# A change to a kernel

A Trainium2 kernel in raw Bass. Each change is traced through the code before it is run; then its result is given, and at the end why.

## The inputs

From the reference program:

~~~python
D_MODEL = 1024
BATCH = 1
SEQ = 128
DEPTH = 2
DEC_BATCH = 1
DEC_SEQ = 512
PAST_LEN = 128
GRID_W = 64
HEAD_DIM = 64
N_GROUPS = 4
GROUP_WIDTH = D_MODEL // N_GROUPS
N_HEADS = GROUP_WIDTH // HEAD_DIM
D_FF = ((8 * D_MODEL // 3 + 255) // 256) * 256
N_MOD = 9
GLA_RANK = 16
GLA_TAU = 16.0
CHUNK = 64
Q_BLOCK = 128
NA_KH = 8
NA_KW = 16
NA_QC = 16
NA_KCB = NA_QC + NA_KW
ROPE_BASE = 10000.0
EPS = 1e-6
SPLIT_SIZES = (GROUP_WIDTH,) * 4 + (2 * GLA_RANK,) + (GROUP_WIDTH,) * 3 + (GROUP_WIDTH,) * 4 + (2 * N_HEADS, 2 * N_HEADS) + (GROUP_WIDTH,) * 4
N_IN = sum(SPLIT_SIZES)
SPLIT_POINTS = tuple(int(s) for s in np.cumsum(SPLIT_SIZES)[:-1])
kernel_name = 'hybrid_diffusion_step'
~~~

The reference program's inputs, by name, type and shape:

~~~text
x_prompt: float32 [1, 128, 1024]
x_sample: float32 [1, 512, 1024]
cache_na_k: float32 [1, 2, 4, 128, 64]
cache_na_v: float32 [1, 2, 4, 128, 64]
state_gla: float32 [1, 2, 2, 4, 64, 64]
state_mlstm_C: float32 [1, 2, 2, 4, 64, 64]
state_mlstm_n: float32 [1, 2, 2, 4, 64]
state_mlstm_m: float32 [1, 2, 2, 4]
state_ret: float32 [1, 2, 2, 4, 64, 64]
c: float32 [1, 1024]
c_ctx: float32 [1024]
w_mod: float32 [2, 1024, 9216]
b_mod: float32 [2, 9216]
norm_w: float32 [2, 6, 1024]
ffn_w1: float32 [2, 2, 1024, 2816]
ffn_w3: float32 [2, 2, 1024, 2816]
ffn_w2: float32 [2, 2, 2816, 1024]
w_in: float32 [2, 1024, 3888]
w_out: float32 [2, 1024, 1024]
gla_w_a2: float32 [2, 2, 16, 256]
gla_b_a: float32 [2, 2, 256]
gla_norm_w: float32 [2, 64]
na_rpb: float32 [2, 4, 15, 31]
mlstm_b_i: float32 [2, 2, 4]
mlstm_b_f: float32 [2, 2, 4]
ret_decay: float32 [2, 2, 4]
ret_norm_w: float32 [2, 64]
~~~

## The kernel

This version passes the check below. Parts that the changes do not touch are left out, as marked.

~~~python
import concourse.bass as bass
from concourse import mybir
from contextlib import ExitStack
FP = mybir.dt.float32
FR = mybir.dt.float32r
ALU = mybir.AluOpType
ACT = mybir.ActivationFunctionType
AXX = mybir.AxisListType.X
P = 128
DM = 1024
KT = DM // P
SEQ, DEC = 128, 512
NTOK = SEQ + DEC
NT = NTOK // P
HALF = NTOK // 2
DEPTH = 2
FF = 2816
FT = FF // P
HD = 64
NH = 4
GW = NH * HD
EPS = 1e-6
BANK = 512
# ... lines 24 to 31 left out
ROWS, GRID_W, WIN = DEC // 64, 64, 16
# ... lines 33 to 63 left out
AFTER = {p[0]: i + 1 for i, p in enumerate(PIECES) if p[0] is not None}
# ... lines 65 to 70 left out
for _name, _w in (("ident", P), ("ones", P), ("rope", NT * 2 * HD), ("namask", HD), ("causal", 2 * P),
                  ("anti", 2 * P), ("block", P), ("blockn", SW), ("diff", 2 * P), ("posrow", 2 * P),
                  ("poscol", 2), ("carry", NTOK), ("pick", 2)):
# ... lines 74 to 78 left out
for _name, _w in (("bmod", 9 * KT), ("normw", 6 * KT), ("ba", 4), ("gb", 1), ("m0", 1), ("rd", 12),
                  ("gnw", HD), ("rnw", HD), ("kc", 2 * P), ("vc", GW)):
# ... lines 81 to 83 left out
def build(nc, I, O):
    ctx = ExitStack()
    with ctx:
# ... lines 87 to 93 left out
        x_flat = sb("xT", KT * NTOK)[:, :]
        xT = x_flat.rearrange("p (k n) -> p k n", k=KT)
        spill = nc.dram_tensor("spill", (P, KT, NTOK), FP, kind="Internal").ap()
# ... lines 97 to 103 left out
        rstd = sb("rstd", NTOK)
# ... lines 105 to 107 left out
        h2 = split_sb("h2", KT * NTOK)[:, :, :].rearrange("p s (k n) -> p s k n", k=KT)
# ... lines 109 to 114 left out
        a2 = nc.alloc_sbuf_tensor_at("hidden", [P, 2, GF_T * NTOK], FR, offset=arena_at)[:, :, :]\
            .rearrange("p s (k n) -> p s k n", k=GF_T)
        ps = ctx.enter_context(nc.psum_tensor("ps", [P, 8 * BANK], FP))
# ... lines 118 to 123 left out
        def area(a, w):
            return arena[:, a:a + w]
        def tiles(ap, n):
            return ap.rearrange("p (t n) -> p t n", t=n)
        sqb = area(2 * GF_T * NTOK, NTOK)
        mrow = area(2 * GF_T * NTOK + NTOK, 256)
        yT = tiles(area(ARENA_W - KT * NTOK, KT * NTOK), KT)
        FM = tiles(area(0, 2560), 4)
        Vc = area(2560, 1300).rearrange("p (t h w) -> p t h w", t=NT, h=NH)
        ktC = [area(3864 + 1280 * z, 1280) for z in range(2)]
        Oc = area(6424, 1280)
        CT = area(7704, 1300).rearrange("p (t h w) -> p t h w", t=NT, h=NH)
        WL = [area(9004 + 512 * i, 512).rearrange("p (a f i) -> p a f i", a=2, f=2) for i in (0, 1)]
        GY = area(10028, NTOK)
        GT = area(10668, 160).rearrange("p (t a r) -> p t a r", t=NT, a=4)
        Asb = [area(10832 + 512 * i, 512).rearrange("p (a f i) -> p a f i", a=2, f=2) for i in (0, 1)]
        Tst = area(11856, 1300).rearrange("p (t f w) -> p t f w", t=NT, f=2)
        Sin = area(13156, 1300).rearrange("p (t f w) -> p t f w", t=NT, f=2)
        wa2 = area(14456, 4 * P)
        cat = [tiles(area(15616 + 1280 * i, 1280), 2) for i in range(3)]
        OT = tiles(area(19456, 1280), NT)
        OTh = area(19456, 1280).rearrange("p (a e) -> p a e", e=HD)
        GX = rstd[:, :]
        GM, GF, GK = area(7704, NTOK), area(8344, NTOK), area(9004, NTOK)
        FMa = tiles(x_flat[:, 0:2560], 4)
        Va, Ga = x_flat[:, 2560:3840], x_flat[:, 3840:5120]
        QA = [area(16896, 1280), area(6424, 1280)]
        KA = [area(18176, 1280), area(7704, 1280)]
        ktA = area(5144, 1280)
        RQK = tiles(area(0, 2560), NT)
        Vd, Gd = area(2560, 1280), area(3864, 1280)
        rot = [area(9004 + 512 * i, 512) for i in (0, 1)]
        Dm = area(18176, 1024).rearrange("p (z a f i) -> p z a f i", z=2, a=2, f=2)
        qdec = area(10288, 512).rearrange("p (z f i) -> p z f i", z=2, f=2)
        FMd = tiles(x_flat[:, 0:2560], 4)
        ktD = x_flat[:, 2560:3840]
        QD = tiles(x_flat[:, 3840:5120], 2)
        qk2 = nc.alloc_sbuf_tensor_at("na_qk", [P, 2, 4 * NTOK], FR, offset=arena_at + 4 * 5144)[:, :, :]\
            .rearrange("p s (f n) -> p s f n", f=4)
        kc2 = nc.alloc_sbuf_tensor_at("na_kc", [P, 2, 2 * P], FR, offset=arena_at + 4 * 14456)[:, :, :]\
            .rearrange("p s (f n) -> p s f n", f=2)
        knew = tiles(area(10288, 2 * P), 2)
# ... lines 166 to 172 stand in the diff
        anti = C("anti").rearrange("p (z i) -> p z i", z=2)
        once = lambda name: ctx.enter_context(nc.semaphore(name))
        cond_loaded, const_loaded, x_loaded = once("cond_loaded"), once("const_loaded"), once("x_loaded")
        rpb_loaded = sem("rpb_loaded")
        wa2_loaded = sem("wa2_loaded")
        first_loaded = [sem(f"first{i}_loaded") for i in range(SLOTS)]
        loaded = [sem(f"slot{i}_loaded") for i in range(SLOTS)]
        pool_hi = sem("pool_hi")
        split_done = sem("split_done")
        mrow_ready = sem("mrow_ready")
        mtr_done = sem("mtr_done")
        turn_begun = sem("turn_begun")
        split_begun = sem("split_begun")
        a_hi = sem("a_hi")
        a_lo = sem("a_lo")
        acc_add = sem("acc_add")
        y_scaled = sem("y_scaled")
        y_norm = sem("y_norm")
# ... lines 191 to 253 left out
        na_s = sem("na_s")
        na_read = sem("na_read")
# ... lines 256 to 259 left out
        na_ptc = sem("na_ptc")
        na_o = sem("na_o")
        na_oc = sem("na_oc")
# ... lines 263 to 271 left out
        use = lambda n: 16 * ((n if n < MOD_U else n - MOD_U) // SLOTS + 1)
# ... lines 273 to 277 left out
        HEADS = [(h // 2, h % 2) for h in range(NH)]
# ... lines 279 to 304 left out
        with nc.Fori(0, DEPTH) as l:
            with nc.Block() as block:
# ... lines 307 to 358 left out
                def _(pool):
                    def split(n, words, i=0, du=2):
# ... lines 361 to 371 left out
                        for q in range(PARTS):
                            at = slice(q * step, (q + 1) * step)
                            nc.gpsimd.tensor_scalar(w[:, 0, at], src[:, at], 1.0, 1.0, ALU.mult, ALU.mult)\
                                .then_inc(pool_hi, 1)
                        for q in range(PARTS):
                            at = slice(q * step, (q + 1) * step)
# ... lines 378 to 404 left out
                def _(pe):
                    mm = pe.matmul
# ... lines 407 to 411 left out
                    def three_pass(out, w, x, first, last):
                        mm(out, w[0], x[0], start=first, stop=False)
                        mm(out, w[0], x[1], start=False, stop=False)
                        return mm(out, w[1], x[0], start=False, stop=last)
                    def mod(n, i=0, du=2):
                        pe.wait_ge(arrival(n), i * (8 * du) + use(n))
                        pe.wait_ge(unit_evac, i * du + (whole(n) + 1))
                        w = tiles(slot_ap(n, SLOT_W), KT)
                        for k in range(KT):
                            strip = slice(k % 4 * 32, k % 4 * 32 + 2)
                            last = mm(ps[strip, half(n):half(n) + 256], cond[:, k, :], w[:, k, :],
                                      start=k < 4, stop=k >= 4)
                        last.then_inc(unit_done, 1)
                    def mod_turn(n, q, i=0):
                        pe.wait_ge(mrow_ready, i + (q + 1))
                        pe.sem_inc(turn_begun, 1)
                        for m in range(2):
                            c = half(n) + BANK + 2 * m
                            last = mm(ps[:, c:c + 2], mrow[:, m * P:(m + 1) * P], C("pick"), start=True, stop=True)
                        last.then_inc(mtr_done, 1)
                    def sums(v, n=None):
                        if n:
                            pe.wait_ge(unit_evac, EV(n - 1))
                        if v and v % 2 == 0:
                            for k in range(KT):
                                pe.wait_ge(sq_ready, KT * v + k + 1)
                                for a in range(2):
                                    last = mm(ps[:, (2 + a) * BANK:(2 + a) * BANK + HALF], ones, yT[:, k, a * HALF:(a + 1) * HALF],
                                              start=k == 0, stop=k == KT - 1)
                        else:
                            pe.wait_ge(acc_add, KT * ((v + 1) // 2 + 1))
                            for a in range(2):
                                last = mm(ps[:, (2 + a) * BANK:(2 + a) * BANK + HALF], ones, rstd[:, a * HALF:(a + 1) * HALF],
# ... lines 445 to 448 left out
                    def feature_major(base, w, x, cols=P, between=None, need=None):
                        nk = w.shape[2]
                        for a in range(2):
                            for k in range(nk):
                                if need and a == 0:
                                    need(k)
                                last = three_pass(ps[0:cols, base + a * BANK:base + a * BANK + HALF],
# ... lines 456 to 461 left out
                    def first_products(s, base, blocks):
                        for k in range(KT):
                            pe.wait_ge(h_ready, KT * s + k + 1)
                            for b, w in enumerate(blocks):
                                for a in range(2):
                                    c = base + (2 * b + a) * BANK
                                    last = three_pass(ps[0:w.shape[3], c:c + HALF], (w[:, 0, k, :], w[:, 1, k, :]),
# ... lines 469 to 527 left out
                    def dense(count):
                        for _ in range(count):
                            p = next(line)
                            n, kind, i, j = PIECES[p]
                            if p >= 2 and BY_DVE[p - 2]:
                                pe.wait_ge(dense_dve, N_DVE[p - 2])
                            elif p >= 2:
                                pe.wait_ge(dense_act, N_ACT[p - 2])
                            if kind == "pre":
                                last = mm(ps[:, BANK_OF(p):BANK_OF(p) + HALF], wa2[64:96, i * P:(i + 1) * P],
                                          GX[64:96, j * HALF:(j + 1) * HALF], start=True, stop=True)
                                last.then_inc(dense_done, 1)
                                continue
                            pe.wait_ge(split_done, SD(n))
                            nk = 6 if n >= U_O1 else KT
                            w = split_ap(n, nk * 256).rearrange("p s (k c) -> p s k c", k=nk)
                            if kind == "feat":
                                for k in range(nk):
                                    last = three_pass(ps[:, BANK_OF(p):BANK_OF(p) + HALF],
                                                      [w[:, v, k, i * P:(i + 1) * P] for v in range(2)],
                                                      [h2[:, v, k, j * HALF:(j + 1) * HALF] for v in range(2)],
                                                      k == 0, k == nk - 1)
                            else:
                                for t in range(i, i + j):
                                    c = BANK_OF(p) + (t - i) * GW
                                    for k in range(KT):
                                        last = three_pass(ps[:, c:c + GW],
                                                          [h2[:, v, k, t * P:(t + 1) * P] for v in range(2)],
                                                          [w[:, v, k, :] for v in range(2)], k == 0, k == KT - 1)
                            last.then_inc(dense_done, 1)
                    def tr(col, src, rows=P):
                        return pe.transpose(ps[:, col:col + rows], src, ident[0:rows, 0:rows])
# ... lines 560 to 566 left out
                    def scan_group(g, z, k2, q2, qi, kt, v, vw):
                        fill = FILL[g, z]
                        for t in range(NT):
                            if t >= 2:
                                pe.wait_ge(t_done, R(g, z, t - 2))
                            for f in range(2):
                                c = (4 + t % 2) * BANK + f * 2 * vw
                                last = mm(ps[:, c:c + 2 * vw], kt[:, t, f * P:(f + 1) * P],
                                          v[:, t, 2 * f * vw:2 * (f + 1) * vw], start=True, stop=True)
                            last.then_inc(u_done, 1)
                        dense(fill[1])
                        def scores(t):
# ... lines 579 to 583 left out
                            if g == G_C:
                                for f, a in HEADS:
                                    row = z * NH + 2 * f + a
                                    c = b + a * BANK + GW + f * P
                                    mm(ps[:, c:c + P], ident[:, row:row + 1].to_broadcast([P, P]),
                                       GY[:, t * P:(t + 1) * P], start=True, stop=True)
                            for f, a in HEADS:
                                rows = slice(a * HD, (a + 1) * HD)
                                c = b + a * BANK + f * P
                                last = mm(ps[:, c:c + P], k2[rows, f, t * P:(t + 1) * P],
                                          q2[rows, f, t * P:(t + 1) * P], start=True, stop=True)
                            last.then_inc(p_done, 1)
                        def output(t):
# ... lines 597 to 607 left out
                            for h, (f, a) in enumerate(HEADS):
                                last = mm(ps[:, o + h * vw:o + (h + 1) * vw], Asb[t % 2][:, a, f, :],
                                          v[:, t, h * vw:(h + 1) * vw], start=h == 0, stop=own,
                                          skip_group_check=True)
                            if t:
                                for f in range(2):
                                    c = o + f * P if g != G_C else (2 * (t % 2) + f) * BANK + GW
                                    s = (Tst if g == G_A else Sin)[:, t, f, 0:2 * vw]
                                    last = mm(ps[:, c:c + 2 * vw], qi[:, f, t * P:(t + 1) * P], s,
# ... lines 617 to 619 left out
                        for t in range(NT):
                            if t + 1 < NT:
                                scores(t + 1)
                            dense(fill[2 + t])
# ... lines 624 to 644 left out
                    dense(11)
# ... lines 646 to 649 left out
                    dense(3)
                    pe.wait_ge(gate_exp, 1)
                    for t in range(NT):
                        for a, rows in enumerate((GX, GF, GM, GK)):
                            tr((t * 4 + a) * 8, rows[0:8, t * P:(t + 1) * P], 8)
                    for z in range(2):
                        for f in range(2):
                            c = BANK + (z * 2 + f) * NT
                            for a in range(2):
                                row = z * NH + 2 * f + a
                                last = mm(ps[a * HD:(a + 1) * HD, c:c + NT],
# ... lines 661 to 663 left out
                    for z in range(2):
                        if z == 0:
                            dense(FILL[G_C, z][0])
                            pe.wait_ge(kt_ready, 2)
                        else:
                            pe.wait_ge(wa2_loaded, 16)
                            dense(FILL[G_C, z][0])
                            pe.wait_ge(ot_done, R(G_C, 0, NT - 1))
                        scan_group(G_C, z, FM[:, 2:4, :], FM[:, 0:2, :], FM[:, 0:2, :], tiles(ktC[z], NT),
                                   Vc.rearrange("p t h w -> p t (h w)"), HD + 1)
                    dense(1)
                    pe.wait_ge(ot_done, R(G_C, 1, NT - 1))
                    concat(1)
                    dense(1)
                    for z in range(2):
                        if z:
                            dense(1)
# ... lines 681 to 684 left out
                        ten_turns(lambda i: tiles(KA[z], 2)[:, i % 2, i // 2 * P:(i // 2 + 1) * P],
                                  akt_done, akt_ready, 3 * z)
                        dense(FILL[G_A, z][0])
                        pe.wait_ge(akt_ready, 3 * z + 3)
                        scan_group(G_A, z, tiles(KA[z], 2), tiles(QA[z], 2), tiles(QA[z], 2),
                                   tiles(ktA, NT), tiles(Va, NT), HD)
                    dense(2)
                    pe.wait_ge(ot_done, R(G_A, 1, NT - 1))
                    concat(2)
                    pe.wait_ge(rot_ready, 1)
                    pe.wait_ge(cat_done, 6)
                    for t in range(NT):
                        if t >= 2:
                            pe.wait_ge(rt_evac, t - 1)
                        for f in range(4):
                            last = tr((2 + t % 2) * BANK + f * P, RQK[:, t, f * P:(f + 1) * P])
                        last.then_inc(rt_done, 1)
                    pe.wait_ge(rt_evac, NT)
                    for z in range(2):
                        if z:
                            pe.wait_ge(ot_done, R(G_D, 0, NT - 1))
                        dense(FILL[G_D, z][0])
                        pe.wait_ge(kt_ready, 2 + z + 1)
                        scan_group(G_D, z, FMd[:, 2:4, :], FMd[:, 0:2, :], QD, tiles(ktD, NT), tiles(Vd, NT), HD)
                    dense(3)
                    pe.wait_ge(ot_done, R(G_D, 1, NT - 1))
# ... lines 711 to 734 stand in the diff
                            pe.wait_ge(na_ptc, b)
# ... lines 736 to 770 stand in the diff
                    w = split_ap(U_O2, SLOT_W).rearrange("p s (k c) -> p s k c", k=2)
                    for m in range(KT):
                        if m >= 4:
                            pe.wait_ge(y_sum, m - 3)
                        for a in range(2):
                            c = (2 * (m % 4) + a) * BANK
                            for k in range(2):
                                last = three_pass(ps[:, c:c + HALF],
                                                  [w[:, v, k, m * P:(m + 1) * P] for v in range(2)],
                                                  [h2[:, v, 6 + k, a * HALF:(a + 1) * HALF] for v in range(2)],
                                                  k == 0, k == 1)
                        last.then_inc(dense_done, 1)
                    pe.wait_ge(y_sum, KT)
                    sums(3, U_FFN[2])
                    sums(4, U_FFN[2])
                    ffn(2, 1)
                    sums(5, U_ALL)
                @block.scalar
                def _(act):
                    def fn(out, in_, f, **kw):
                        return act.activation(out, in_, f, **kw)
                    def ln_exp():
                        act.preload_act_table_set("natural_log_exp_and_others")
                    def norm(v, n0):
                        for k in range(KT):
# ... lines 796 to 808 left out
                            if v % 2:
# ... lines 810 to 812 left out
                                for c, cols in enumerate((slice(0, SEQ), slice(SEQ, NTOK))):
                                    last = fn(yT[:, k, cols], yT[:, k, cols], ACT.Copy,
# ... lines 815 to 821 left out
                    def modulate(s):
                        for k in range(KT):
                            act.wait_ge(hmul_ready, KT * s + k + 1)
                            for c, cols in enumerate((slice(0, SEQ), slice(SEQ, NTOK))):
# ... lines 826 to 828 left out
                    def ffn(s, j):
                        def one(n, i2, f, count, per):
# ... lines 831 to 834 left out
                            fn(f, rstd[:, :], ACT.Copy).then_inc(a_hi, 1)
# ... lines 836 to 839 left out
                        for grp in range(2):
# ... lines 841 to 843 left out
                            if s == 0:
                                with act.Fori(0, GF_T) as i:
                                    one(n + 1, i, hi[:, bass.ds(i * NTOK, NTOK)], c, 1)
                            else:
                                with act.Fori(0, GF_T // 2) as i:
                                    for u in range(2):
                                        one(n + u, i, hi[:, bass.ds(i * (2 * NTOK) + u * NTOK, NTOK)], c + u, 2)
                                one(n + GF_T - 1, 0, a2[:, 0, GF_T - 1, :], c + GF_T - 1, 0)
                    tail = iter(range(len(PIECES)))
                    def drain(count):
                        for _ in range(count):
# ... lines 855 to 857 left out
                            cols = slice(j * HALF, (j + 1) * HALF)
                            src = ps[:, BANK_OF(p):BANK_OF(p) + (HALF if kind != "tok" else j * GW)]
                            if kind == "pre":
                                z, f = i // 2, i % 2
                                b = W("ba")[:, i:i + 1]
                                fn(tiles(KA[z], 2)[:, f, cols], src, ACT.Abs, bias=b)
                                last = fn(tiles(QA[z], 2)[:, f, cols], src, ACT.Identity, bias=b)
                            elif kind == "tok":
                                dst = {U_C + 2: None, U_C + 3: Oc, U_A: Va, U_A + 3: Ga, U_D: RQK[:, :, 0:GW],
                                       U_D + 1: RQK[:, :, GW:2 * GW], U_D + 2: Vd, U_D + 3: Gd, U_B + 2: Vn}[n]
                                if n == U_C + 2:
                                    last = fn(Vc[:, i:i + j, :, 0:HD],
                                              src.rearrange("p (t h e) -> p t h e", t=j, h=NH), ACT.Copy)
                                else:
                                    if len(dst.shape) == 2:
                                        dst = tiles(dst, NT)
                                    last = fn(dst[:, i:i + j, :], tiles(src, j), ACT.Copy,
                                              scale=QSCALE if n == U_D else 1.0)
                            elif n in (U_B, U_B + 1):
                                f = 2 * (n - U_B) + i
                                if n == U_B + 1 and j == 0:
                                    act.wait_ge(qd_ready, 2)
                                    fn(knew[:, i, :], src[:, 0:P], ACT.Copy)
                                fn(qk2[:, 0, f, cols], src, ACT.Copy, scale=QSCALE if n == U_B else 1.0)\
                                    .then_inc(dense_hi, 1)
                                continue
                            else:
# ... lines 885 to 888 left out
                                last = fn(dst, src, ACT.Copy, scale=QSCALE if n in (U_C, U_A + 1) else 1.0)
                            last.then_inc(dense_act, 1)
                    def ten_copies(dst, turned, copied, n):
                        for g, (a, w) in enumerate(((0, 512), (512, 512), (1024, 256))):
                            act.wait_ge(turned, n + g + 1)
                            b = (2 + g % 2) * BANK
                            fn(dst[:, a:a + w], ps[:, b:b + w], ACT.Copy).then_inc(copied, 1)
                    def softplus(buf, n):
                        act.drain()
                        fn(buf, buf, ACT.Exp, scale=-1.0)
                        act.drain()
                        return fn(buf, buf, ACT.Ln, bias=1.0)
                    def head_rstd(c):
                        ln_exp()
                        act.wait_ge(nrm_in, c)
                        fn(small[:, 64:84], small[:, 64:84], ACT.Ln, scale=1.0 / HD, bias=eps)
                        act.drain()
                        fn(small[:, 64:84], small[:, 64:84], ACT.Exp, scale=-0.5).then_inc(nrm_out, 1)
                    def concat(c):
                        ten_copies(cat[c - 1].rearrange("p k n -> p (k n)"), cat_t, cat_done, 3 * (c - 1))
                    def cat_upper(k):
# ... lines 910 to 916 stand in the diff
                        if Z(g, z) > 1:
                            act.wait_ge(o_done, R(g, z, -1))
                        src = I["st_c"][l, z] if g == G_C else I["st_ad"][l, 0 if g == G_A else 1, z]
                        act.dma_start(Sin[:, order(z)[0], :, 0:w], src).then_inc(init_loaded, 16)
                    def state_out(g, z):
                        w = SW if g == G_C else P
                        act.wait_ge(t_done, R(g, z, 0))
                        act.dma_start((O["mc"], O["gla"], O["ret"])[g][l, z], Tst[:, 0, :, 0:w]).then_inc(st_out, 16)
                    def decays(z):
                        act.wait_ge(ad_ready, z + 1)
                        d = small[:, DEC_AT[z]:DEC_AT[z] + 30]
                        fn(QA[z], KA[z], ACT.Exp, scale=1.0 / TAU)
                        fn(KA[z], KA[z], ACT.Exp, scale=-1.0 / TAU)
                        fn(d, d, ACT.Exp, scale=1.0 / TAU).then_inc(ae_ready, 1)
                    eps = small[:, 255:256]
                    act.wait_ge(x_loaded, 16)
                    act.wait_ge(const_loaded, 16)
# ... lines 934 to 948 left out
                    act.dma_start(O["mm"][l], small[0:8, 0:1]).then_inc(m_out, 16)
# ... lines 950 to 955 left out
                    fn(GT.rearrange("p t a r -> p (t a r)"), ps[:, 0:160], ACT.Copy)
                    fn(small[:, 24:44], ps[:, BANK:BANK + 20], ACT.Copy).then_inc(gate_cols, 1)
# ... lines 958 to 985 left out
                    for z in range(2):
# ... lines 987 to 998 left out
                        else:
                            act.wait_ge(lg_ready, 2)
                            for zz in range(2):
                                for h, (f, a) in enumerate(HEADS):
# ... lines 1003 to 1019 left out
                    for t in range(NT):
                        act.wait_ge(rt_done, t + 1)
                        b = (2 + t % 2) * BANK
                        fn(FMd[:, :, t * P:(t + 1) * P], tiles(ps[:, b:b + BANK], 4), ACT.Copy).then_inc(rt_evac, 1)
# ... lines 1024 to 1031 left out
                    fn(Gd, Gd, ACT.Silu).then_inc(act_gate, 1)
                    drain(1)
                    head_rstd(2)
                    drain(2)
                    act.dma_start(rpb, I["rpb"][l]).then_inc(rpb_loaded, 16)
                    act.wait_ge(spilled, 16)
                    act.dma_start(xT, spill).then_inc(reloaded, 16)
                    act.dma_start(O["nak"][l], knew).then_inc(na_out, 16)
                    act.dma_start(O["nav"][l], Vn[:, 0, :]).then_inc(na_out, 16)
                    for k in range(4):
                        cat_upper(k)
                    concat(3)
                    for k in (4, 5):
                        cat_upper(k)
                    ln_exp()
                    def probs(b):
                        n = P if b < NH else NTOK
                        act.wait_ge(na_max, b + 1)
# ... lines 1050 to 1063 stand in the diff
                        turned(b)
                        if b + 2 < NT * NH:
                            probs(b + 2)
                        if b >= NH:
                            drain(1)
                    cat_upper(6)
                    cat_upper(7)
                    act.wait_ge(na_out, 32)
                    norm(3, 0)
                    norm(4, 0)
                    modulate(2)
                    ffn(2, 1)
                    norm(5, U_ALL - KT)
                @block.vector
                def _(dve):
                    V = nc.vector
                    dve.sem_inc(unit_evac, 2)
                    dve.sem_inc(a_lo, 1)
# ... lines 1082 to 1086 left out
                    normw = tiles(W("normw"), 6)
# ... lines 1088 to 1090 left out
                    def mod_cols(n, q, i1=0):
                        dve.wait_ge(mtr_done, i1 + (q + 1))
                        m = i1 * 2 + 2 * q
                        V.tensor_tensor(modS[:, bass.ds(m, 2), :], tiles(ps[:, half(n) + BANK:half(n) + BANK + 4], 2),
# ... lines 1095 to 1115 left out
                    def norm_step(s, k):
                        parts = tuple(enumerate((slice(0, SEQ), slice(SEQ, NTOK))))
# ... lines 1118 to 1145 left out
                    def ffn(s, j):
# ... lines 1147 to 1162 left out
                        y0 = ARENA_W - KT * NTOK
                        for grp in range(2):
# ... lines 1165 to 1167 left out
                            if s == 0:
                                mod_rows(n, 0)
                                with dve.Fori(0, GF_T) as i:
                                    mod_cols(n, q, i)
                                    one(n + 1, i, bass.ds(i * NTOK, NTOK), c, 1)
# ... lines 1173 to 1175 left out
                            else:
                                with dve.Fori(0, GF_T // 2) as i:
                                    for u in range(2):
                                        one(n + u, i, bass.ds(i * (2 * NTOK) + u * NTOK, NTOK), c + u, 2)
                                one(n + GF_T - 1, 0, slice((GF_T - 1) * NTOK, GF_T * NTOK), c + GF_T - 1, 0)
# ... lines 1181 to 1185 left out
                            with dve.Fori(0, KT // 2 - 1) as i:
                                for u in range(2):
                                    down(n + 2 + u, i, arena[:, bass.ds(i * (2 * NTOK) + (y0 + (2 + u) * NTOK), NTOK)],
# ... lines 1189 to 1193 left out
                    def lows(count):
                        for _ in range(count):
# ... lines 1196 to 1198 left out
                            cols = slice(j * HALF, (j + 1) * HALF)
                            dve.wait_ge(dense_hi, N_DVE[p])
                            V.scalar_tensor_tensor(qk2[:, 1, f, cols], ps[:, BANK_OF(p):BANK_OF(p) + HALF],
                                                   QSCALE if n == U_B else 1.0, qk2[:, 0, f, cols].bitcast(FP),
                                                   ALU.mult, ALU.subtract).then_inc(dense_dve, 1)
                    def scan_group(g, z, bmask, decay, between=None):
                        def attention(t):
# ... lines 1206 to 1213 left out
                            if g == G_C:
                                for f, a in HEADS:
# ... lines 1216 to 1229 left out
                        def output(t):
                            dve.wait_ge(o_done, R(g, z, t))
                            o = (4 + t % 2) * BANK
                            if g == G_C:
                                out = tiles(ps[:, o:o + 2 * SW], NH)
                                if t == 0:
                                    V.tensor_copy(CT[:, t], out).then_inc(ot_done, 1)
                                else:
                                    b = 2 * (t % 2) * BANK
                                    inter = tiles(ps[:, b:b + 2 * BANK], 2)[:, :, GW:GW + SW]
# ... lines 1240 to 1246 left out
                            elif z == 0:
                                V.tensor_copy(OT[:, t, :], ps[:, o:o + GW]).then_inc(ot_done, 1)
                            else:
                                V.tensor_tensor(OT[:, t, :], OT[:, t, :], ps[:, o:o + GW], ALU.add)\
# ... lines 1251 to 1254 left out
                        for t in range(NT):
                            dve.wait_ge(u_done, R(g, z, t))
                            c = (4 + t % 2) * BANK
                            u = tiles(ps[:, c:c + 2 * w], 2)
# ... lines 1259 to 1293 left out
                    def cat_lower(k):
                        dve.wait_ge(cat_hi, k + 1)
                        V.tensor_tensor(h2[:, 1, k, :], cat[k // 2][:, k % 2, :], h2[:, 0, k, :].bitcast(FP),
# ... lines 1297 to 1320 left out
                    Tq = area(11856, 1280).rearrange("p (a e) -> p a e", e=HD)
# ... lines 1322 to 1357 left out
                    V.memset(area(2560, 1300), 1.0)
# ... lines 1359 to 1369 left out
                    for z, rows in ((1, slice(0, 8)), (0, slice(0, 4))):
                        for cols, init in (((0, SEQ), 0.0), ((SEQ, NTOK), m0[rows, :])):
                            s = slice(*cols) if z == 0 else slice(cols[1] - 1, cols[0] - 1 if cols[0] else None, -1)
                            V.tensor_tensor_scan(out=GM[rows, s], data0=GY[rows, s], data1=GX[rows, s], initial=init,
                                                 op0=ALU.add, op1=ALU.max)
                        s = slice(None) if z == 0 else slice(None, None, -1)
                        V.tensor_tensor_scan(out=GF[rows, s], data0=carry[rows, :], data1=GY[rows, s], initial=0.0,
# ... lines 1377 to 1392 left out
                    V.tensor_tensor(tiles(GF[0:8, :], NT), tiles(GY[0:8, :], NT),
                                    mprev.unsqueeze(2).to_broadcast([8, NT, P]), ALU.add)
                    V.tensor_tensor(tiles(GK[0:8, :], NT), tiles(GX[0:8, :], NT),
# ... lines 1396 to 1398 left out
                    keys = ps[:, 2 * BANK:2 * BANK + 1280].rearrange("p (t h e) -> p t h e", t=NT, h=NH)
                    for z in range(2):
                        V.tensor_tensor(ktC[z].rearrange("p (t h e) -> p t h e", t=NT, h=NH), keys,
                                        GT[:, :, 3, z * NH:(z + 1) * NH].unsqueeze(3).to_broadcast([P, NT, NH, HD]),
                                        ALU.mult).then_inc(kt_ready, 1)
                    def log_decay(z, part):
                        s = slice(None) if z == 0 else slice(None, None, -1)
# ... lines 1406 to 1408 left out
                        elif part in (1, 2):
                            dve.drain()
                            V.tensor_tensor_scan(out=tiles(QA[z], 2)[:, part - 1, s], data0=carry,
                                                 data1=tiles(KA[z], 2)[:, part - 1, s], initial=0.0,
                                                 op0=ALU.mult, op1=ALU.add)
                        else:
                            dve.drain()
                            b3 = tiles(QA[z], 2 * NT)
                            mid, end = (b3[:, :, 63], b3[:, :, P - 1]) if z == 0 else (b3[:, :, 64], b3[:, :, 0])
                            V.tensor_tensor(tiles(KA[z], 2 * NT), b3, mid.unsqueeze(2).to_broadcast([P, 2 * NT, P]),
# ... lines 1419 to 1423 left out
                    for z in range(2):
# ... lines 1425 to 1430 left out
                        dt = tiles(d, NT)
# ... lines 1432 to 1447 left out
                    V.tensor_tensor(OT, OT, tiles(Oc, NT), ALU.mult).then_inc(fin_ready, 1)
# ... lines 1449 to 1451 left out
                    def rotate(t):
                        if t == 0:
                            dve.wait_ge(dense_act, N_ACT[AFTER[U_D + 1] - 1])
                        x8 = tiles(RQK[:, t, :], 2 * NH)
                        x5 = RQK[:, t, :].rearrange("p (h a b e) -> p h a b e", h=2 * NH, a=2, b=2)
# ... lines 1457 to 1464 left out
                        last = V.tensor_tensor(RQK[:, t, :], RQK[:, t, :], rot[t % 2], ALU.add)
# ... lines 1466 to 1489 left out
                    kc = tiles(W("kc"), 2)
                    dve.wait_ge(dec_ready, 1)
                    for z in range(2):
                        if z:
                            dve.wait_ge(o_done, R(G_D, 0, NT - 1))
                        V.tensor_tensor(ktD.rearrange("p (t h e) -> p t h e", t=NT, h=NH),
                                        RQK[:, :, GW:2 * GW].rearrange("p t (h e) -> p t h e", h=NH),
# ... lines 1497 to 1502 left out
                        V.tensor_tensor(QD.rearrange("p f (t i) -> p f t i", t=NT),
                                        FMd[:, 0:2, :].rearrange("p f (t i) -> p f t i", t=NT),
                                        qdec[:, z].unsqueeze(2).to_broadcast([P, 2, NT, P]), ALU.mult)\
                            .then_inc(qd_ready, 1)
                        scan_group(G_D, z, C("block"), lambda f, t: small[:, 168 + 2 * z + f:169 + 2 * z + f],
                                   lambda t: lows(1) if t else None)
                    V.tensor_copy(kc2[:, 0], kc)
                    dve.drain()
                    V.tensor_tensor(kc2[:, 1], kc, kc2[:, 0].bitcast(FP), ALU.subtract)
                    head_norm(2, W("rnw"), Gd, True)
                    for k in range(4):
                        cat_lower(k)
                    dve.drain()
                    def na_in(b):
                        t, h = b // NH, b % NH
                        c = (h % 2) * BANK
                        s = SB[b % 2]
# ... lines 1520 to 1532 stand in the diff
                                        negate=True).then_inc(na_max, 1)
                    def na_norm(b):
                        sb, n = SB[b % 2], P if b < NH else NTOK
                        dve.wait_ge(na_e, b + 1)
                        V.reciprocal(small[:, 220 + b:221 + b], small[:, 200 + b:201 + b])
# ... lines 1538 to 1559 stand in the diff
                            r3 = rpb.rearrange("p (m c) -> p m c", c=HD)
                            V.tensor_tensor(r3, r3, C("namask").unsqueeze(1).to_broadcast([P, 14 * NH, HD]), ALU.add)
                            dve.drain()
                    cat_lower(6)
                    cat_lower(7)
                    for m in range(KT):
                        dve.wait_ge(dense_done, len(PIECES) + m + 1)
                        V.tensor_tensor(halves(yT[:, m, :]), halves(yT[:, m, :]), acc(2 * (m % 4) * BANK), ALU.add)\
                            .then_inc(y_sum, 1)
                        if m >= 2:
                            add_square(3, m - 2)
                    for k in (KT - 2, KT - 1):
                        add_square(3, k)
                    dve.wait_ge(reloaded, 16)
                    norm_out(1)
                    norm_in(2)
                    ffn(2, 1)
                    norm_out(2)
# ... lines 1578 to 1586 left out
def constants():
# ... lines 1588 to 1590 left out
        at, w = CONSTS[name]
# ... lines 1592 to 1595 left out
    tok = np.arange(DEC)
# ... lines 1597 to 1615 left out
    put("carry", np.broadcast_to(np.arange(NTOK) % P != 0, (P, NTOK)))
    return c
def lay_out(v):
    import numpy as np
    f = np.float32
    def blocks(w, cols):
        n = w.shape[-1] // cols
# ... lines 1623 to 1626 left out
    d["x"] = np.ascontiguousarray(x.T.reshape(KT, P, NTOK).transpose(1, 0, 2))
# ... lines 1628 to 1634 left out
    sizes = [GW] * 4 + [32] + [GW] * 7 + [8, 8] + [GW] * 4
    at = np.concatenate([[0], np.cumsum(sizes)])
# ... lines 1637 to 1644 left out
    wo = v["w_out"].reshape(DEPTH, 4, GW, DM)[:, [2, 0, 3, 1]].reshape(DEPTH, KT, P, DM)
# ... lines 1646 to 1666 left out
    part("vc")[:] = v["cache_na_v"][0].transpose(0, 2, 1, 3).reshape(DEPTH, P, GW)
# ... lines 1668 to 1670 left out
    for h in range(NH):
        fa, a = h // 2, h % 2
        rows, cols = slice(a * HD, (a + 1) * HD), slice(a * HD, (a + 1) * HD)
        st[:, 0, :, rows, fa, cols] = v["state_gla"][0, :, :, h]
        st[:, 1, :, rows, fa, cols] = v["state_ret"][0, :, :, h]
        sc[:, :, rows, fa, a * (HD + 1):a * (HD + 1) + HD] = v["state_mlstm_C"][0, :, :, h]
        sc[:, :, rows, fa, a * (HD + 1) + HD] = v["state_mlstm_n"][0, :, :, h]
# ... lines 1678 to 1683 left out
OUTS = {"y": (P, KT, NTOK), "nak": (DEPTH, P, 2, P), "nav": (DEPTH, P, GW), "gla": (DEPTH, 2, P, 2, P),
        "ret": (DEPTH, 2, P, 2, P), "mc": (DEPTH, 2, P, 2, SW), "mm": (DEPTH, 8, 1)}
def kernel(**inputs):
# ... lines 1687 to 1691 left out
    I = {k: nc.dram_tensor("in_" + k, a.shape, FP, kind="ExternalInput").ap() for k, a in arrays.items()}
# ... lines 1693 to 1696 left out
    y = o["y"].transpose(2, 1, 0).reshape(NTOK, DM)
# ... lines 1698 to 1702 left out
    mm = o["mm"][:, :, 0].reshape(1, DEPTH, 2, NH)
    return (np.ascontiguousarray(y[:SEQ])[None], np.ascontiguousarray(y[SEQ:])[None],
            np.ascontiguousarray(nak), np.ascontiguousarray(nav),
            heads(o["gla"], HD, 0, HD), heads(o["mc"], HD + 1, 0, HD), heads(o["mc"], HD + 1, HD, HD + 1)[..., 0],
            np.ascontiguousarray(mm), heads(o["ret"], HD, 0, HD))
~~~

## The check

Each version is built for the chip and then run in the instruction-level simulator with its race detector on. The run must end, and the outputs must be finite and agree with the reference within bounds. A version can fail by a data race, a semaphore race, a deadlock, NaN or inf, wrong values, a read of memory that it has not written, or a refusal by the build. The simulator fills memory that was never written with NaN and refuses most reads of bytes that still belong to an earlier tile.

## Change 1, to the kernel above

~~~diff
--- before.py
+++ after.py
@@ -166,7 +166,7 @@
         Vn = RQK[:, :, 0:GW]
         SB = [area(2560 + NTOK * i, NTOK) for i in (0, 1)]
         cat.append(tiles(area(3864, 1280), 2))
-        PT = area(14968, NTOK)
+        PT = [tiles(area(14968, NTOK), NT), RQK[:, :, GW:GW + P]]
         rpb = area(10832, NH * 14 * HD)
         ident, ones = C("ident"), C("ones")
         causal = C("causal").rearrange("p (z i) -> p z i", z=2)
@@ -711,24 +711,27 @@
                     concat(3)
                     vc = W("vc")
                     vb = Vn
-                    def na_scores(b):
-                        t, h = b // NH, b % NH
-                        f, a = HEADS[h]
-                        if b >= 2:
-                            pe.wait_ge(na_read, b - 1)
-                        if b >= 3:
-                            pe.wait_ge(na_oc, b - 2)
-                        rows = slice(a * HD, (a + 1) * HD)
-                        c = a * BANK
-                        q = [qk2[rows, p, f, t * P:(t + 1) * P] for p in range(2)]
-                        def keys(c, k):
-                            return three_pass(ps[:, c:c + k[0].shape[-1]], q, k, True, True)
+                    def na_scores(pair):
+                        t, f = pair // 2, pair % 2
+                        if pair:
+                            pe.wait_ge(na_read, 2 * pair)
+                        if pair >= 2:
+                            pe.wait_ge(na_oc, pair - 1)
+                        def keys(columns, source, k):
+                            for i, j in ((0, 0), (0, 1), (1, 0)):
+                                for a in range(2):
+                                    rows = slice(a * HD, (a + 1) * HD)
+                                    c = columns[a]
+                                    last = mm(ps[:, c:c + k.stop - k.start], qk2[rows, i, f, t * P:(t + 1) * P],
+                                              source[rows, j, k], start=(i, j) == (0, 0), stop=i == 1)
+                                    if (i == 1) and (t == 0 or source is not key):
+                                        last.then_inc(na_s, 1)
+                        key = qk2[:, :, 2 + f, :]
                         if t == 0:
-                            last = keys(c, [qk2[rows, p, 2 + f, 0:P] for p in range(2)])
+                            keys((0, BANK), key, slice(0, P))
                         else:
-                            keys(c, [qk2[rows, p, 2 + f, P:NTOK] for p in range(2)])
-                            last = keys((4 + a) * BANK, [kc2[rows, p, f, :] for p in range(2)])
-                        last.then_inc(na_s, 1)
+                            keys((0, BANK), key, slice(P, NTOK))
+                            keys((4 * BANK, 5 * BANK), kc2[:, :, f, :], slice(0, P))
                     def na_turn(b):
                         pe.wait_ge(na_n, b + 1)
                         if b:
@@ -736,35 +739,38 @@
                         for j in range(1 if b < NH else NT):
                             last = tr(2 * BANK + j * P, SB[b % 2][:, j * P:(j + 1) * P])
                         last.then_inc(na_pt, 1)
-                    def na_values(b):
-                        t, h = b // NH, b % NH
+                    def na_values(pair):
+                        t, f = pair // 2, pair % 2
                         n = 1 if t == 0 else NT
-                        pe.wait_ge(na_ptc, b + 1)
-                        if b >= 2:
-                            pe.wait_ge(na_oc, b - 1)
-                        if b + 1 < NT * NH:
-                            pe.wait_ge(na_read, b + 2)
-                        o = (5 - b % 2) * BANK + GW
-                        rows = slice(h % 2 * HD, (h % 2 + 1) * HD)
+                        pe.wait_ge(na_ptc, 2 * pair + 2)
+                        if pair:
+                            pe.wait_ge(na_oc, pair)
+                        if pair + 1 < NT * 2:
+                            pe.wait_ge(na_read, 2 * pair + 4)
                         for j in range(n):
                             v = vb[:, 0, :] if t == 0 else vb[:, 1 + j, :] if j < NT - 1 else vc
-                            last = mm(ps[rows, o:o + P], v[:, h * HD:(h + 1) * HD], PT[:, j * P:(j + 1) * P],
-                                      start=j == 0, stop=j == n - 1)
-                        last.then_inc(na_o, 1)
+                            for a in range(2):
+                                h = 2 * f + a
+                                last = mm(ps[a * HD:(a + 1) * HD, 5 * BANK + GW:5 * BANK + GW + P], v[:, h * HD:(h + 1) * HD],
+                                          PT[a][:, j, :], start=j == 0, stop=j == n - 1)
+                                if j == n - 1:
+                                    last.then_inc(na_o, 1)
                     pe.wait_ge(dense_dve, N_DVE[-1])
                     na_scores(0)
-                    na_scores(1)
                     pe.wait_ge(dense_act, N_ACT[AFTER[U_B + 2] - 1])
                     pe.wait_ge(cat_done, 9)
-                    for b in range(NT * NH):
-                        na_turn(b)
-                        if b + 2 < NT * NH:
-                            na_scores(b + 2)
-                        if b == NH:
+                    for pair in range(NT * 2):
+                        na_turn(2 * pair)
+                        if pair + 1 < NT * 2:
+                            na_scores(pair + 1)
+                        if pair == 2:
                             pe.wait_ge(cat_split, 6)
-                        if b >= NH:
+                        if pair >= 2:
                             dense(1)
-                        na_values(b)
+                        na_turn(2 * pair + 1)
+                        if pair >= 2:
+                            dense(1)
+                        na_values(pair)
                     pe.wait_ge(split_done, SD(U_O2))
                     pe.wait_ge(cat_split, KT)
                     pe.wait_ge(dense_act, N_ACT[-1])
@@ -910,7 +916,7 @@
                         if k < 6:
                             act.wait_ge(cat_done, 3 * (k // 2 + 1))
                         else:
-                            act.wait_ge(na_oc, NT * NH)
+                            act.wait_ge(na_oc, NT * 2)
                         fn(h2[:, 0, k, :], cat[k // 2][:, k % 2, :], ACT.Copy).then_inc(cat_hi, 1)
                     def state_in(g, z):
                         w = SW if g == G_C else P
@@ -1050,14 +1056,11 @@
                         fn(SB[b % 2][:, 0:n], SB[b % 2][:, 0:n], ACT.Exp, bias=small[:, 176 + b:177 + b],
                            accum_out=small[:, 200 + b:201 + b]).then_inc(na_e, 1)
                     def turned(b):
-                        n = P if b < NH else NTOK
+                        n = 1 if b < NH else NT
                         act.wait_ge(na_pt, b + 1)
-                        if b:
-                            act.wait_ge(na_o, b)
-                        for a in range(0, n, BANK):
-                            w = min(BANK, n - a)
-                            last = fn(PT[:, a:a + w], ps[:, 2 * BANK + a:2 * BANK + a + w], ACT.Copy)
-                        last.then_inc(na_ptc, 1)
+                        if b >= 2:
+                            act.wait_ge(na_o, 2 * (b // 2))
+                        fn(PT[b % 2][:, 0:n, :], tiles(ps[:, 2 * BANK:2 * BANK + n * P], n), ACT.Copy).then_inc(na_ptc, 1)
                     probs(0)
                     probs(1)
                     for b in range(NT * NH):
@@ -1520,13 +1523,14 @@
                         dve.wait_ge(na_s, b + 1)
                         if b >= 2:
                             dve.wait_ge(na_pt, b - 1)
+                        d = (4 + h % 2) * BANK
                         if t == 0:
                             V.tensor_copy(s[:, 0:P], ps[:, c:c + P]).then_inc(na_read, 1)
                             n = P
                         else:
                             m = (h * 14 + 6 - 2 * (t - 1)) * HD
                             V.tensor_tensor(s[:, 0:DEC], ps[:, c:c + DEC], rpb[:, m:m + DEC], ALU.add)
-                            V.tensor_copy(s[:, DEC:NTOK], ps[:, c + 4 * BANK:c + 4 * BANK + P]).then_inc(na_read, 1)
+                            V.tensor_copy(s[:, DEC:NTOK], ps[:, d:d + P]).then_inc(na_read, 1)
                             n = NTOK
                         dve.drain()
                         V.tensor_reduce(out=small[:, 176 + b:177 + b], in_=s[:, 0:n], op=ALU.max, axis=AXX,
@@ -1538,22 +1542,21 @@
                         dve.drain()
                         V.tensor_scalar(sb[:, 0:n], sb[:, 0:n], small[:, 220 + b:221 + b], None, ALU.mult)\
                             .then_inc(na_n, 1)
-                    def na_outp(b):
-                        t, h = b // NH, b % NH
-                        rows = slice(h % 2 * HD, (h % 2 + 1) * HD)
-                        dve.wait_ge(na_o, b + 1)
-                        o = (5 - b % 2) * BANK + GW
-                        V.tensor_copy(cat[3][rows, h // 2, t * P:(t + 1) * P], ps[rows, o:o + P]).then_inc(na_oc, 1)
+                    def na_outp(pair):
+                        t, f = pair // 2, pair % 2
+                        dve.wait_ge(na_o, 2 * pair + 2)
+                        V.tensor_copy(cat[3][:, f, t * P:(t + 1) * P], ps[:, 5 * BANK + GW:5 * BANK + GW + P]).then_inc(na_oc, 1)
                     na_in(0)
                     na_in(1)
                     na_norm(0)
-                    for b in range(NT * NH):
-                        if b + 1 < NT * NH:
-                            na_norm(b + 1)
-                        if b + 2 < NT * NH:
-                            na_in(b + 2)
-                        na_outp(b)
-                        if b == 1:
+                    for pair in range(NT * 2):
+                        na_norm(2 * pair + 1)
+                        if pair + 1 < NT * 2:
+                            na_in(2 * pair + 2)
+                            na_in(2 * pair + 3)
+                            na_norm(2 * pair + 2)
+                        na_outp(pair)
+                        if pair == 0:
                             cat_lower(4)
                             cat_lower(5)
                             dve.wait_ge(rpb_loaded, 16)
~~~

### Trace

1. Inventory, in diff order.
- `PT` becomes two buffers: area 14968..15608, and `RQK[:, :, GW:GW + P]`.
- `na_scores` takes a pair of heads. It writes banks 0/1 and 4/5, waits on `na_read` and `na_oc`, and increments `na_s` twice.
- `na_values` takes a pair. Both heads go to bank 5, columns 256..383, on partitions 0-63 and 64-127, with two `na_o` increments.
- The PE loop runs 10 pairs, with `dense(1)` twice per pair from pair 2.
- `cat_upper` waits for `na_oc` 10.
- `turned` writes `PT[b % 2]` with one ACT copy and waits on `na_o`.
- `na_in` reads the cached scores at `d`.
- `na_outp` copies all 128 partitions and increments `na_oc` once per pair. The DVE loop runs over pairs.

2. Does `PT[1]` overlap live data? `RQK = tiles(area(0, 2560), NT)` has 512 columns per t. `Vn` is 0:256 and `PT[1]` is 256:384 of each. `SB` starts at 2560, `cat[3]` at 3864 and `qk2` at 5144. The old contents of 256:512 are the retention keys. PE transposed them before `rt_evac`, and DVE last read them for `ktD`, ahead of `na_in(0)` in its stream. ACT first writes `PT[1]` in `turned(1)`, after `na_pt` 2, which follows DVE's `na_n` 2. The nav DMA reads `Vn[:, 0, :]`, columns 0:256 only. Later users of area 0.. are the FFN's `a2` writes, which follow `cat_upper(6)` and its wait for the last output. The region is free and is written before it is read.

3. Score arithmetic. The passes are (0,0), (0,1), (1,0): q hi·k hi, q hi·k lo, q lo·k hi, the same products as `three_pass`. Start is on the first and stop on i == 1. `source[rows, j, k]` is `qk2[rows, j, 2+f, k]`, or `kc2[rows, j, f, k]` for the cache. Widths are 128 or 512, so each stays in one bank. `key` is assigned after `def keys` but before the calls, so the closure resolves, and `source is not key` compares the same object. For t == 0 there are two increments; for t ≥ 1 the key call gives none and the cache call gives two. The total is 20, matching `na_s` b + 1.

4. Is head a=0 signalled too early? Its increment is on its own final product. The Trainium skill's TensorE page states that matmuls complete in program order, so banks 0 and 4 are complete. PE may then still write bank 5 (or bank 1 at t=0) for a=1, while DVE reads banks 0 and 4. These are different banks. The two row tiles write different banks in each step, so the row-tile collision rule is respected.

5. `d = (4 + h % 2) * BANK` equals the former `c + 4 * BANK`. The operand is unchanged.

6. Bank reuse on PE. PE order is turn(2p), scores(p+1), dense, turn(2p+1), dense, values(p).
- scores(1) waits `na_read` 2, so b=0 and b=1 have been read.
- scores(p+1) waits `na_read` 2p+2 and `na_oc` p. The latter covers outp(p-1), the last read of output in bank 5.
- values(0) waits `na_read` 4, so scores of b=2 and b=3 have been read.
- values(4) waits `na_read` 12 and `na_oc` 4, so bank 5 has been read for scores through b=11 and outputs through pair 3.
- values(9) has no `na_read` wait, but values(8) already waited for 20.
No DVE read of bank 5 meets a PE write.

7. Do the two accumulation groups in bank 5 disturb each other? a=0 writes partitions 0-63 and a=1 writes 64-127, the same columns, interleaved over j. The Trainium skill's PSUM page makes the zero region bank × written quadrants, and these are disjoint. It also permits different column tiles in one bank. Printed `mod` interleaves four such strips without `skip_group_check`, so the check takes the form. The scores left in bank 5 are closed groups, already read; later starts clear only bits.

8. `PT` hazards. `turned(2)` waits `na_o` 2, so values(0) is finished, and `turned(3)` waits the same 2, covering `PT[1]`. For b=19 the wait is 18, values(8). values(p) waits `na_ptc` 2p+2, so both copies are present. The transposed scratch in banks 2/3 is guarded by the unchanged `pe.wait_ge(na_ptc, b)`.

9. Is the single ACT copy legal? `ps[:, 1024:1664]` spans banks 2 and 3. The Trainium skill's advanced page says TRN2 may read multiple PSUM banks with one instruction. Shapes are [128, n, 128] on both sides for n = 1 and n = 5, fp32, into SBUF. The destination step of 512 stays within its row.

10. Deadlock, first trips. DVE does in(0), in(1), norm(0). PE turn(0) has `na_n` 1, then scores(1) has `na_read` 2. ACT turned(0) follows `na_pt` 1. DVE norm(1) needs `na_e` 2 from `probs(1)`, already ahead of the ACT loop. in(2) needs `na_s` 3 and `na_pt` 1, both available. in(3) needs `na_pt` 2: PE turn(1) needs `na_n` 2, given by norm(1), and `na_ptc` 1. norm(2) needs `probs(2)`, which follows turned(0) and in(2). values(0) needs `na_ptc` 2 and `na_read` 4. outp(0) follows. All are satisfiable.

11. Middle trip p=4. DVE runs norm(9), in(10), in(11), norm(10), outp(4). in(11) waits `na_pt` 10, turn(9). Turn(9) needs norm(9) and turned(8), which needs `na_o` 8 from values(3). Between them on PE sits dense number 8, which needs the drain two pieces earlier, in ACT iteration 6 on the printed alternation. Dense number 9 needs the drain of iteration 7, behind `probs(9)`, whose in(9) ran in DVE pair 3. ACT iteration 8 does turned(8), `probs(10)`, drain of number 8; turned(9) then needs turn(9) only. values(4) waits behind these without a cycle.
Last trip: DVE runs norm(19), outp(9). `probs(19)` was issued at b=17. values(9) needs `na_oc` 9. It terminates.

12. Dense count: formerly b = 4..19, 16 pieces; now pairs 2..9 twice, 16. ACT still drains one per b ≥ 4. The `cat_split` 6 wait precedes the first of them. `cat_lower(4)` and `(5)` run in DVE pair 0, and their `cat_hi` is raised before the ACT loop.

13. rpb timing. Pair 0 runs in(2) and in(3), both t=0, then waits `rpb_loaded` and adds the mask, with a drain. The first rpb reader is in(4), in pair 1. The mask is applied in time.

14. `SB` reuse. in(b) waits `na_pt` b-1, so turn(b-2) has read that buffer. `kc2` is first read by scores(2) after `na_read` 4, which DVE increments after writing it.

15. Output. `cat[3][:, f, t*P:...]` with f = h//2 and partition half h%2 matches the old placement. `na_oc` totals 10 and `cat_upper` waits 10. The final projection into bank 5 follows `cat_split` KT, hence the last outp. Any other `na_oc` wait would be in left-out lines; none is printed.

16. Weighing. No printed line yields a fault. The riskiest new access is the shared use of bank 5 by cached scores and both outputs; `pe.wait_ge(na_read, 2 * pair + 4)` together with `pe.wait_ge(na_oc, pair - 1)` closes it. Next is `PT[1]` inside `RQK`, closed by the `na_o` wait and the column split. The forecast is that the version passes.

Verdict before the run: it passes the check (chance of passing: 88 in 100).

### Result

The version passed the check. It also gave the right result on a Trainium2 chip.

## Why change 1 passed

A near version failed with a data race:

~~~text
PsumBankConflict: PSUM bank conflict (core 0): PE WRITE(ps) and the earlier PE WRITE(ps) both use PSUM bank 4, partitions 0-31, and nothing orders them: the earlier instruction is PE instruction #5780 and engine PE is only synchronized with PE instructions through #5770. PSUM collision: two Tensor Engine matmuls from different row tiles (stationary operands at SBUF partitions 0 and 64, tiling mode 64x128) write the same PSUM bank quadrant (partitions 0-127 and 0-127) without ordering. The PE array runs different row tiles of one tiling mode concurrently; on trn2 this is NRT error 1004 (PSUM_COLLISION) at 4 or more fp32 columns per matmul and silently wrong sums at 1-2 columns.
[cut]
~~~

From that version to this one:

~~~diff
--- before.py
+++ after.py
@@ -716,4 +716,6 @@
                         if pair:
                             pe.wait_ge(na_read, 2 * pair)
+                        if pair >= 2:
+                            pe.wait_ge(na_oc, pair - 1)
                         def keys(columns, source, k):
                             for i, j in ((0, 0), (0, 1), (1, 0)):
@@ -730,5 +732,5 @@
                         else:
                             keys((0, BANK), key, slice(P, NTOK))
-                            keys((4 * BANK, 4 * BANK + P), kc2[:, :, f, :], slice(0, P))
+                            keys((4 * BANK, 5 * BANK), kc2[:, :, f, :], slice(0, P))
                     def na_turn(b):
                         pe.wait_ge(na_n, b + 1)
@@ -744,9 +746,11 @@
                         if pair:
                             pe.wait_ge(na_oc, pair)
+                        if pair + 1 < NT * 2:
+                            pe.wait_ge(na_read, 2 * pair + 4)
                         for j in range(n):
                             v = vb[:, 0, :] if t == 0 else vb[:, 1 + j, :] if j < NT - 1 else vc
                             for a in range(2):
                                 h = 2 * f + a
-                                last = mm(ps[a * HD:(a + 1) * HD, 5 * BANK:5 * BANK + P], v[:, h * HD:(h + 1) * HD],
+                                last = mm(ps[a * HD:(a + 1) * HD, 5 * BANK + GW:5 * BANK + GW + P], v[:, h * HD:(h + 1) * HD],
                                           PT[a][:, j, :], start=j == 0, stop=j == n - 1)
                                 if j == n - 1:
@@ -1520,5 +1524,5 @@
                         if b >= 2:
                             dve.wait_ge(na_pt, b - 1)
-                        d = 4 * BANK + h % 2 * P
+                        d = (4 + h % 2) * BANK
                         if t == 0:
                             V.tensor_copy(s[:, 0:P], ps[:, c:c + P]).then_inc(na_read, 1)
@@ -1542,5 +1546,5 @@
                         t, f = pair // 2, pair % 2
                         dve.wait_ge(na_o, 2 * pair + 2)
-                        V.tensor_copy(cat[3][:, f, t * P:(t + 1) * P], ps[:, 5 * BANK:5 * BANK + P]).then_inc(na_oc, 1)
+                        V.tensor_copy(cat[3][:, f, t * P:(t + 1) * P], ps[:, 5 * BANK + GW:5 * BANK + GW + P]).then_inc(na_oc, 1)
                     na_in(0)
                     na_in(1)
~~~

The place most easily broken is the PE array itself. In `keys`, head a=0 takes its stationary rows from partition 0 and head a=1 from partition 64, so adjacent matmuls are different row tiles that may run at once. The deciding rule is that two row tiles of one tiling mode must not write one bank and quadrant unordered. The message states it, and so does the Trainium skill's PSUM page. `keys((0, BANK), key, slice(P, NTOK))` and `keys((4 * BANK, 5 * BANK), kc2[:, :, f, :], slice(0, P))` give each head its own bank.

The near version had `(4 * BANK, 4 * BANK + P)`: disjoint columns, but both in bank 4. Its message names bank 4, stationary partitions 0 and 64, tiling mode 64x128, which fits those lines.

Moving head 1 to bank 5 makes scores share that bank with the outputs. Outputs shift to column `GW`. `pe.wait_ge(na_read, 2 * pair + 4)` holds `na_values` until the next pair's scores are read, and `pe.wait_ge(na_oc, pair - 1)` holds the scores until the older output is copied. `d = (4 + h % 2) * BANK` reads the new place. Leaving out only one of these waits was not run.

The trace in hindsight. Right. Step 4 decided it: "The two row tiles write different banks in each step" is exactly what the near version lacked. Step 6 closed the bank 5 sharing that this layout brings.

One count is false. Step 11 says "dense number 8"; in pair 4 that call is the fifth of the 16, since pairs 2 and 3 make four. Its 8 and 9 are the old per-head indices. The waits it names still hold, so the conclusion stands.

Step 11's drain rule leans on `BY_DVE` and the lines of `drain`, which are left out. Step 7 inferred the acceptance of interleaved groups from `mod`. The pass settles that acceptance and the absence of a deadlock; the chip run supports the bank-spanning ACT copy.

To carry over. When matmuls of two heads at stationary partitions 0 and 64 in one tiling mode are interleaved, check that they do not write one PSUM bank and quadrant unordered, since disjoint columns are not enough, and, if one is moved to another bank, recheck the waits of whatever else uses the bank moved to.
